# A change to a kernel

A Trainium2 kernel in raw Bass for eight cores. Each change is traced through the code before it is run; then its result is given, and at the end why.

## The inputs

From the reference program:

~~~python
D_MODEL = 1024
BATCH = 8
SEQ = 2048
DEPTH = 1
DEC_BATCH = 128
DEC_SEQ = 4
PAST_LEN = 16384
PAGE_SIZE = 128
N_META = 16
POOL_WINDOWS = (2, 4, 8, 16)
N_POOL_GROUPS = len(POOL_WINDOWS)
POOL_W = D_MODEL // 2
POOL_GC = POOL_W // N_POOL_GROUPS
POOL_BUF = max(POOL_WINDOWS) - 1
CONV_W = D_MODEL - POOL_W
CONV_HEADS = 4
CONV_K = 3
CONV_BUF = CONV_K - 1
MIX_W = POOL_W + CONV_W
IN_W = POOL_W + 3 * CONV_W
D_FF = 4 * D_MODEL
EPS = 1e-6
kernel_name = "hymba_pool_shortconv_decode_step"
def setup_inputs(seed: int = 0) -> dict:
    key = jax.random.key(seed)
    ks = jax.random.split(key, 16)
    f32 = jnp.float32
    n = lambda k, s, sc: jax.random.normal(k, s, f32) * sc
    return {
        "x_prompt": n(ks[0], (BATCH, SEQ, D_MODEL), 1.0),
        "x_sample": n(ks[1], (DEC_BATCH, DEC_SEQ, D_MODEL), 1.0),
        "state_pool": n(ks[2], (DEPTH, DEC_BATCH, POOL_BUF, POOL_W), 1.0),
        "state_conv": n(ks[3], (DEPTH, DEC_BATCH, CONV_BUF, CONV_W), 1.0),
        "meta_tokens": n(ks[4], (N_META, D_MODEL), 1.0),
        "norm1_g": 1.0 + n(ks[5], (DEPTH, D_MODEL), 0.05),
        "w_in": n(ks[6], (DEPTH, D_MODEL, IN_W), D_MODEL ** -0.5),
        "pool_w": n(ks[7], (DEPTH, N_POOL_GROUPS, POOL_GC, POOL_GC), POOL_GC ** -0.5),
        "pool_scale": 1.0 + n(ks[8], (DEPTH, POOL_W), 0.1),
        "conv_w": n(ks[9], (DEPTH, CONV_K, CONV_W), CONV_K ** -0.5),
        "w_out": n(ks[10], (DEPTH, MIX_W, D_MODEL), MIX_W ** -0.5),
        "norm2_g": 1.0 + n(ks[11], (DEPTH, D_MODEL), 0.05),
        "w1": n(ks[12], (DEPTH, D_MODEL, D_FF), D_MODEL ** -0.5),
        "w2": n(ks[13], (DEPTH, D_FF, D_MODEL), D_FF ** -0.5),
        "final_g": 1.0 + n(ks[14], (D_MODEL,), 0.05),
    }
~~~

## The kernel

This version passes the check below. Parts that the changes do not touch are left out, as marked.

~~~python
import contextlib
import numpy as np
import concourse.bass as bass
import concourse.mybir as mybir
from concourse.bass_utils import run_bass_kernel_spmd
F32 = mybir.dt.float32
BF16 = mybir.dt.bfloat16
U8 = mybir.dt.uint8
ALU = mybir.AluOpType
AF = mybir.ActivationFunctionType
N_CORES = 8
D = 1024
SEQ = 2048
NMETA = 16
NSEQ_S = 16
TS = 4
NS = NSEQ_S * TS
EPS = 1e-6
POOL_WIN = (2, 4, 8, 16)
PROMPT_COLS = (448, 464, 464, 448, 224)
NG = len(PROMPT_COLS)
LAST = NG - 1
SKIP = tuple(NMETA if g == 0 else 0 for g in range(NG))
CSKIP = tuple(NMETA - 2 if g == 0 else 0 for g in range(NG))
SCOLS = tuple(NS if g == LAST else 0 for g in range(NG))
M_OUT = tuple(PROMPT_COLS[g] + SCOLS[g] for g in range(NG))
N_IN = tuple(SKIP[g] + M_OUT[g] for g in range(NG))
NB = max(N_IN)
H = 16
UL = H + max(PROMPT_COLS)
# ... lines 31 to 36 stand in the diff
        self.passed = {}
    def wait_ge(self, sem, count):
        if count > self.passed.get(id(sem), 0):
            self.queue.wait_ge(sem, count)
            self.passed[id(sem)] = count
def build_nc():
    nc = bass.Bass("TRN2", target_bir_lowering=False)
    def din(name, shape):
        return nc.dram_tensor(name, list(shape), F32, kind="ExternalInput").ap()
    def dout(name, shape):
        return nc.dram_tensor(name, list(shape), F32, kind="ExternalOutput").ap()
    xg = [din("x%d" % g, [4, 128, 2, N_IN[g]] if g < 2 else [128, 8, N_IN[g]]) for g in range(NG)]
    cst_d = din("cst", [128, 40])
    sp_d = din("sp", [128, 4, 240])
    sc_d = din("sc", [128, 4, 32])
    win0_d = din("win0", [4, 128, 2, 4, 128])
    win_d = din("win", [3, 4, 128, 8, 128])
# ... lines 54 to 60 stand in the diff
    nps = dout("nps", [128, 4, 240])
    ncs = dout("ncs", [128, 4, 32])
    TOTAL = 212736
    big = nc.alloc_sbuf_tensor("big", [128, TOTAL], U8)
    cur = [0]
    def carve(nbytes, dt, pattern=None, at=None, **kw):
        if at is None:
            off = cur[0]
            cur[0] += (nbytes + 63) // 64 * 64
        else:
            off = at
        assert off + nbytes <= TOTAL, (off, nbytes)
        v = big[:, off:off + nbytes].bitcast(dt)
        if pattern:
            v = v.rearrange(pattern, **kw)
        return v
# ... lines 77 to 80 left out
    H2_OFF, H2 = [], []
# ... lines 82 to 96 left out
    WIN = [carve(8 * 512 * 2, BF16, "p (c k e) -> p c k e", c=4, k=8) for _ in range(4)]
    WOUT_OFF = cur[0]
    WOUT = carve(8 * 1024 * 2, BF16, "p (k e) -> p k e", k=8)
    R2 = cur[0]
    UB = carve(4 * UL * 4, F32, "p (c n) -> p c n", c=4)
    UBS_OFF = cur[0]
    UBS = carve(4 * 304 * 4, F32, "p (c n) -> p c n", c=4)
    ZB = carve(4 * UL * 4, F32, "p (c n) -> p c n", c=4)
    ZBS = carve(4 * 96 * 4, F32, "p (c n) -> p c n", c=4)
    PT = [carve(UL * 4, F32) for _ in range(2)]
    R2_END = cur[0]
    MD_OFF = cur[0]
    MD = [carve(8 * NB * 2, BF16, "p (k n) -> p k n", k=8) for _ in range(2)]
    CV_OFF = cur[0]
    carve(4 * M_OUT[LAST] * 4, F32)
# ... lines 112 to 117 stand in the diff
    LO = carve(NB * 2, BF16)
    RS = carve(NB * 4, F32)
    PWF = carve(512 * 4, F32, "p (g c) -> p g c", g=4, at=H2_OFF[4])
    PWS = carve(512 * 2, BF16, "p (g c) -> p g c", g=4, at=H2_OFF[4] + 2048)
    CT = carve(4 * NB * 4, F32, "p (c n) -> p c n", c=4, at=H2_OFF[2])
    STG = [carve(4096, F32, "p (k n) -> p k n", k=2, at=o) for o in [X_OFF[2] + 4096 * j for j in range(3)] + [X_OFF[3] + 8192]]
    U1 = carve(4 * UL * 4, F32, "p (c n) -> p c n", c=4, at=X_OFF[3])
# ... lines 125 to 135 stand in the diff
    psall = nc.alloc_psum_tensor("psall", [128, 4096], F32).ap()
    PSP = [psall[:, i * 1024:(i + 1) * 1024].rearrange("p (t n) -> p t n", t=2) for i in range(4)]
    def ubuf(g):
        return U1 if g == 1 else UB
    def cvbuf(g, p):
# ... lines 141 to 146 stand in the diff
        return [(kind, g, p) for p in range(2)]
    ROUND = (two("u", 0) + two("u", 1) + two("c", 0) + two("h", 0) + [("c", 1, 0), ("b", 0, 0), ("c", 1, 1), ("b", 0, 1)] + two("h", 1) + four("o", 0)
             + two("b", 1) + four("o", 1) + two("u", 2) + two("c", 2) + two("h", 2) + two("b", 2) + two("u", 3) + two("c", 3) + two("h", 3) + two("b", 3)
             + four("o", 2) + two("u", 4) + two("c", 4) + two("h", 4) + four("o", 3) + two("b", 4) + four("f", 0) + four("o", 4) + four("f", 1))
# ... lines 151 to 159 stand in the diff
        return N_IN[v] if v < 5 else M_OUT[v % 5]
    def norm_dst(v, k):
        g = v % 5
        return H2[g][:, k:k + 1, :] if v < 5 else H2[g][:, k:k + 1, SKIP[g]:] if v < 10 else xcols(g, k, k + 1)
# ... lines 164 to 169 left out
    def tail_pair(p):
        return PSP[(p + 1) % 2]
    def tail_squares(half, p):
        return (CV0 if p == 0 else SQ[p % 2])[:, :, half * TM:half * TM + TM]
    SQUARE_V = (0, 5, 70, 74, 76, 80)
    with contextlib.ExitStack() as st:
        def sem(name):
            return st.enter_context(nc.semaphore(name))
        cst_in, pwf_in, sp_in, sc_in = sem("cst_in"), sem("pwf_in"), sem("sp_in"), sem("sc_in")
        x_in = [[sem("x%d_%d_in" % (g, j)) for j in range(4)] if g < 2 else sem("x%d_in" % g) for g in range(NG)]
        win0_in = [sem("win0_%d_in" % j) for j in range(4)]
# ... lines 181 to 187 stand in the diff
        cast_v, cast_a = sem("cast_v"), sem("cast_a")
        u_full, c_full, h_full, b_full, o_full = sem("u_full"), sem("c_full"), sem("h_full"), sem("b_full"), sem("o_full")
        f_full, d_full, t_full, stat_full, fold_full = sem("f_full"), sem("d_full"), sem("t_full"), sem("stat_full"), sem("fold_full")
# ... lines 191 to 196 stand in the diff
        stap = [sem("stap%d" % c) for c in range(4)]
        z_halo = [sem("z_halo%d" % c) for c in range(4)]
        pws_set, wout_folded = sem("pws_set"), sem("wout_folded")
        sq_done, sum_chain, hi_done, ln_done, rs_done, applied = sem("sq_done"), sem("sum_chain"), sem("hi_done"), sem("ln_done"), sem("rs_done"), sem("applied")
        t_added, t_sq, t_sum, t_gain_a, t_gain_p, t_ln, t_rs, t_scaled = (sem("t_added"), sem("t_sq"), sem("t_sum"), sem("t_gain_a"), sem("t_gain_p"),
                                                                          sem("t_ln"), sem("t_rs"), sem("t_scaled"))
        block = st.enter_context(nc.Block())
        def emptied(kind, g, p):
            if kind == "u":
                return (u_out_v, 2 * g + p + 1) if g < 2 else (u_out_a, 2 * (g - 2) + p + 1) if g < LAST else (us_out, p + 1)
            if kind == "c":
                return (c_out_v, 2 * g + p + 1) if g < 2 else (c_out_a, 2 * (g - 2) + p + 1) if g < LAST else (cs_out, p + 1)
            if kind == "h":
# ... lines 210 to 219 stand in the diff
            e.wait_ge(win_in[1][0], 16)
            queue.dma_start(out=PWF, in_=pwt_d).then_inc(pwf_in, 16)
            e.wait_ge(wout_in[1], 16)
            e.wait_ge(cast_v, 4)
# ... lines 224 to 226 left out
            e.wait_ge(pool_done, 6)
# ... lines 228 to 233 left out
            e.wait_ge(y_done, 8)
# ... lines 235 to 238 left out
            queue.dma_start(out=npp, in_=UB[:, :, L - 15:L]).then_inc(npp_out, 16)
            e.wait_ge(us_out, 2)
            e.wait_ge(sp_in, 16)
            queue.dma_start(out=nps, in_=UBS[:, :, 64:304]).then_inc(nps_out, 16)
            e.wait_ge(z_done, 10)
            queue.dma_start(out=ncp, in_=ZB[:, :, L - 2:L]).then_inc(ncp_out, 16)
            queue.dma_start(out=ncs, in_=ZBS[:, :, 64:96]).then_inc(ncs_out, 16)
            def store(g, j):
                e.wait_ge(applied, 8 * (8 + g) + 2 * j + 2)
# ... lines 248 to 253 left out
            for j in range(2):
                e.wait_ge(t_scaled, j + 1)
                queue.dma_start(out=yg[LAST][0, j], in_=OUT[0][:, 4 * j:4 * j + 4, :]).then_inc(y_out, 16)
            e.wait_ge(t_scaled, 3)
            queue.dma_start(out=yg[LAST][1, 0], in_=OUT[1][:, 0:4, :]).then_inc(y_out, 16)
            e.wait_ge(y_out, 16 * 20)
            e.wait_ge(npp_out, 16)
            e.wait_ge(nps_out, 16)
            e.wait_ge(ncp_out, 16)
            e.wait_ge(ncs_out, 16)
        @block.tensor
# ... lines 265 to 274 stand in the diff
            def gained(g, k):
                if g == 0:
                    e.wait_ge(gained_v, k + 1)
                elif k in (1, 4, 6):
# ... lines 279 to 281 left out
            def first_stat(j):
                e.wait_ge(first_sum, j + 1)
                ins = queue.matmul(out=PSP[3][:, 0, 0:N_IN[0]], lhsT=ONES32, rhs=SQ4[j][:, 0, 0:N_IN[0]], start=(j == 0), stop=(j == 3))
                if j == 3:
                    ins.then_inc(stat_full, 1)
            def u_step(g, j):
# ... lines 288 to 290 left out
                for c in range(4):
                    ps = claim("u", g, c // 2) if j == 0 and c % 2 == 0 else PSP[pair("u", g, c // 2)]
                    for k in (2 * j, 2 * j + 1):
                        gained(g, k)
                        ins = queue.matmul(out=ps[:, c % 2, 0:N_IN[g]], lhsT=WIN0K[:, k, c, :], rhs=H2[g][:, k, :], start=(k == 0), stop=(k == 7))
                    if j == 3 and c % 2 == 1:
                        ins.then_inc(u_full, 1)
            def stat(v):
# ... lines 299 to 302 left out
                else:
                    e.wait_ge(applied, 8 * (v - 4) + 8)
                queue.matmul(out=PSP[3][:, v % 2, 0:n], lhsT=ONES, rhs=HI[:, 0:n], start=True, stop=False)
                queue.matmul(out=PSP[3][:, v % 2, 0:n], lhsT=ONES, rhs=LO[:, 0:n], start=False, stop=True).then_inc(stat_full, 1)
            def fold(q):
# ... lines 308 to 313 left out
                for t in range(2):
                    ins = queue.matmul(out=PSP[3][:, t, :], lhsT=PWS[:, q, :], rhs=WOUT[:, q, t * 512:(t + 1) * 512], start=True, stop=True)
                ins.then_inc(fold_full, 1)
            def in_proj(kind, g, p, full, fold_at=None, stat_at=None):
# ... lines 318 to 320 left out
                ps = claim(kind, g, p)
                for t in range(2):
# ... lines 323 to 325 left out
                    for k in range(8):
                        if stat_at is not None and stat_at[0:2] == (t, k):
                            stat(stat_at[2])
                        if g >= 2:
                            e.wait_ge(applied, 8 * (g - 2) + k + 1)
                        ins = queue.matmul(out=ps[:, t, 0:n], lhsT=WIN0K[:, k, c, :] if q == 0 else WIN[q][:, c, k, :], rhs=H2[g][:, k, skip:],
# ... lines 332 to 334 left out
                ins.then_inc(full, 1)
            def mixed_chunk(g, k):
                if k == 0:
                    e.wait_ge(pool0_done, g + 1)
                    if g == LAST:
                        e.wait_ge(spool, 1)
                elif k < 4:
                    e.wait_ge(pool_done, 3 * g + k)
                    if g == LAST:
                        e.wait_ge(spool, (5, 10, 16)[k - 1])
                else:
                    e.wait_ge(y_done, 2 * g + (k - 4) // 2 + 1)
# ... lines 347 to 351 left out
            def out_proj(g, p, stat_at=None):
                n, m = M_OUT[g], MD[g % 2]
                order = (4, 5, 6, 7, 0, 1, 2, 3) if g == 0 else (4, 5, 0, 1, 2, 3, 6, 7)
                ps = claim("o", g, p)
                parts = (order[:6], order[6:]) if p == 0 else (order,)
                for part in parts:
                    for t in range(2):
                        d = 2 * p + t
                        for k in part:
# ... lines 361 to 363 left out
                            ins = queue.matmul(out=ps[:, t, 0:n], lhsT=WOUT[:, k, d * 128:(d + 1) * 128], rhs=m[:, k, 0:n],
                                               start=(k == order[0]), stop=(k == order[7]))
                ins.then_inc(o_full, 1)
            def up(i, p, stat_at=None):
                b, g = divmod(i, NG)
                n, h = M_OUT[g], p // 2
                ps = claim("f", i, p)
                e.wait_ge(w1_in[b % 2][h], 16 * (b // 2 + 1))
                for t in range(2):
                    f = 2 * (p % 2) + t
                    for k in range(8):
                        if stat_at is not None and stat_at[0:2] == (t, k):
                            stat(stat_at[2])
                        if b == 0:
                            e.wait_ge(applied, 8 * (3 + g) + k + 1)
# ... lines 379 to 394 stand in the diff
                lo, h = half * TM, p // 2
                ps = claim("f", NSTEP - 1 + half, p)
                for t in range(2):
                    f = 2 * (p % 2) + t
                    for k in range(8):
                        ins = queue.matmul(out=ps[:, t, 0:TM], lhsT=W1H[1][h][:, k, f * 128:(f + 1) * 128], rhs=H2[LAST][:, k, lo:lo + TM],
                                           start=(k == 0), stop=(k == 7))
                ins.then_inc(f_full, 1)
# ... lines 403 to 418 stand in the diff
                out = PSP[2][:, half, 0:TM]
                e.wait_ge(t_sum, (3, 4)[half])
                parts = (0, 2, 3) if half else (0,)
                for p in parts:
                    if p:
                        e.wait_ge(t_sq, 4 * half + p + 1)
                    for t in range(2):
                        ins = queue.matmul(out=out, lhsT=ONES32, rhs=tail_squares(half, p)[:, t, :], start=(p + t == 0), stop=(p == parts[-1] and t == 1))
                ins.then_inc(stat_full, 1)
# ... lines 428 to 439 left out
            queue.matmul(out=PSP[3][:, 1, 0:N_IN[1]], lhsT=ONES32, rhs=SQ4[3][:, 0, 0:N_IN[1]], start=False, stop=True).then_inc(stat_full, 1)
# ... lines 441 to 493 left out
            up(1, 1)
            up(1, 2, stat_at=(0, 1, 9))
            up(1, 3)
# ... lines 497 to 502 stand in the diff
                down(NSTEP - 3, p)
            for p in range(3):
                down(NSTEP - 2, p)
            stat(12)
            down(NSTEP - 2, 3)
# ... lines 508 to 518 left out
        def add_squares(e, queue, v, j):
# ... lines 520 to 524 left out
            queue.tensor_tensor(out=ACC[:, :, 0:n], in0=ACC[:, :, 0:n], in1=SQ[j % 2][:, :, 0:n], op=ALU.add).then_inc(sum_chain, 1)
        def fold_sum(e, queue, v):
            n = norm_n(v)
            e.wait_ge(sum_chain, chain(v) + 3)
            queue.tensor_tensor(out=ACC[:, 0, 0:n], in0=ACC[:, 0, 0:n], in1=ACC[:, 1, 0:n], op=ALU.add).then_inc(sum_chain, 1)
        def low_part(e, queue, v):
            n = norm_n(v)
            e.wait_ge(hi_done, v - 1)
            e.wait_ge(stat_full, v)
            queue.tensor_tensor(out=LO[:, 0:n], in0=ACC[:, 0, 0:n], in1=HI[:, 0:n], op=ALU.subtract).then_inc(sum_chain, 1)
        def conv_rms(e, queue, g, c):
# ... lines 536 to 539 left out
            queue.tensor_tensor(out=cv, in0=cv, in1=RSD[g][0][:, SKIP[g]:SKIP[g] + n], op=ALU.mult).then_inc(tap[c], 1)
        def pool0(e, queue, g):
            u, L = ubuf(g), H + PROMPT_COLS[g]
            u_there(e, g, 0)
            if g >= 2:
                e.wait_ge(o_full, 4 * (g - 2) + 4)
            queue.tensor_tensor(out=MD[g % 2][:, 0, 0:PROMPT_COLS[g]], in0=u[:, 0, H - 1:L - 1], in1=u[:, 0, H:L], op=ALU.subtract).then_inc(pool0_done, 1)
# ... lines 547 to 551 left out
        def spool_add(e, queue, c, level):
            L, Hh, step = 304, 240, 16 << level
            lo = Hh - (POOL_WIN[c] - 2) * 16 + 16 * sum(2 << i for i in range(level))
            src = UBS[:, c, :] if level == 0 else PT[(level - 1) % 2]
# ... lines 556 to 564 left out
        def free_a2(e, i, p):
            if i == 0:
                e.wait_ge(ncp_out, 16)
                e.wait_ge(ncs_out, 16)
                e.wait_ge(spool, 16)
                e.wait_ge(pool_done, 15)
                for c in range(4):
                    e.wait_ge(tap[c], 17)
                    e.wait_ge(stap[c], 3)
            elif i == 1:
                e.wait_ge(o_full, 20)
            else:
                e.wait_ge(d_full, 4 * (min(i, NSTEP - 1) - 2) + 4)
        @block.vector
        def _(queue):
# ... lines 580 to 598 left out
            def scaled_out(g, p, dst, lo, hi, off, power, done):
                kind = "u" if done is u_out_v else "c"
# ... lines 601 to 617 left out
            def z_out(g, p):
                c0, lo, n = 2 * p, (0 if g == 0 else H) + CSKIP[g], PROMPT_COLS[g] + SKIP[g] - CSKIP[g]
                ps = PSP[pair("h", g, p)]
# ... lines 621 to 627 left out
                ins = queue.tensor_tensor(out=z, in0=ps[:, :, 0:n], in1=y, op=ALU.mult)
                if SCOLS[g]:
                    zs = ZBS[:, c0:c0 + 2, 32:96]
                    e.wait_ge(cs_out, p + 1)
                    ins = queue.tensor_tensor(out=zs, in0=ps[:, :, n:n + NS], in1=zs, op=ALU.mult)
# ... lines 633 to 659 left out
            def pool(g, c):
                w, L, i = POOL_WIN[c], H + PROMPT_COLS[g], 3 * g + c - 1
                e.wait_ge(scan_done, i + 1)
                if g >= 2:
                    e.wait_ge(o_full, 4 * (g - 2) + 4)
                queue.scalar_tensor_tensor(out=MD[g % 2][:, c, 0:L - H], in0=ubuf(g)[:, c, H:L], scalar=-float(w), in1=PT[i % 2][:, H:L],
                                           op0=ALU.mult, op1=ALU.add).then_inc(pool_done, 1)
            def spool0():
                e.wait_ge(us_out, 1)
                e.wait_ge(sp_in, 16)
                e.wait_ge(o_full, 12)
                queue.tensor_tensor(out=MD[0][:, 0, PROMPT_COLS[LAST]:M_OUT[LAST]], in0=UBS[:, 0, 224:288], in1=UBS[:, 0, 240:304], op=ALU.subtract).then_inc(spool, 1)
            def spool_end(c):
                levels = c + 1
                e.wait_ge(spool, SPOOL[c] + levels + 1)
                queue.tensor_tensor(out=MD[0][:, c, PROMPT_COLS[LAST]:M_OUT[LAST]], in0=PT[(levels - 1) % 2][:, 240:304], in1=PT[levels % 2][:, 240:304],
                                    op=ALU.add).then_inc(spool, 1)
            def conv_tap(g, c, j):
# ... lines 678 to 680 left out
                queue.scalar_tensor_tensor(out=cv, in0=ZB[:, c, H - 2 + j:H - 2 + j + n], scalar=cw[:, j, c:c + 1], in1=cv, op0=ALU.mult, op1=ALU.add).then_inc(tap[c], 1)
            def conv_stap(c, j):
# ... lines 683 to 685 left out
                queue.scalar_tensor_tensor(out=cv, in0=ZBS[:, c, 16 * j:16 * j + NS], scalar=cw[:, j, c:c + 1], in1=cv, op0=ALU.mult, op1=ALU.add).then_inc(stap[c], 1)
            def y_out_pair(g, p):
# ... lines 688 to 693 left out
                if g >= 2:
                    e.wait_ge(o_full, 4 * (g - 2) + 4)
                queue.tensor_tensor(out=MD[g % 2][:, 4 + c0:6 + c0, 0:n], in0=PSP[pair("b", g, p)][:, :, 0:n], in1=cvbuf(g, p)[:, :, 0:n], op=ALU.mult).then_inc(y_done, 1)
            def add_mixed(g, p):
                x = xcols(g, 2 * p, 2 * p + 2)
                e.wait_ge(o_full, 4 * g + p + 1)
                queue.tensor_tensor(out=x, in0=PSP[pair("o", g, p)][:, :, 0:M_OUT[g]], in1=x, op=ALU.add).then_inc(x_mixed, 1)
            def add_mlp(i, p):
                g = i % NG
                x = xcols(g, 2 * p, 2 * p + 2)
                e.wait_ge(d_full, 4 * i + p + 1)
                queue.tensor_tensor(out=x, in0=PSP[pair("d", i, p)][:, :, 0:M_OUT[g]], in1=x, op=ALU.add).then_inc(x_added, 1)
            def apply(v, k):
# ... lines 707 to 710 left out
                elif v == 4:
                    e.wait_ge(fold_full, 4)
                elif 5 <= v < 10:
                    e.wait_ge(b_full, 2 * g + 2)
                if v >= 10:
# ... lines 716 to 723 stand in the diff
            def tail_add(half, p):
                i = 4 * half + p
                x = X[LAST][:, 2 * p:2 * p + 2, half * TM:half * TM + TM]
                e.wait_ge(t_full, i + 1)
                queue.tensor_tensor(out=x, in0=tail_pair(p)[:, :, 0:TM], in1=x, op=ALU.add).then_inc(t_added, 1)
            def tail_scale(half, j):
# ... lines 730 to 734 left out
                queue.tensor_tensor(out=y, in0=y, in1=PSP[2][:, half, 0:TM].unsqueeze(1).to_broadcast([128, 4, TM]), op=ALU.mult).then_inc(t_scaled, 1)
# ... lines 736 to 966 left out
            fold_sum(e, queue, 9)
            low_part(e, queue, 9)
            square(1, 1, 1, 0, M_OUT[1])
# ... lines 970 to 977 stand in the diff
                    square(17, 2, 1, 0, M_OUT[2])
            for k in range(6):
                apply(10, k)
# ... lines 981 to 987 left out
            square(18, 2, 0, 0, M_OUT[3])
# ... lines 989 to 1028 left out
        def _(queue):
# ... lines 1030 to 1084 left out
            def keep_ws(g, c):
                L, i = H + PROMPT_COLS[g], 3 * g + c - 1
                e.wait_ge(scan_done, i + 1)
                queue.copy(out=WS[:, c:c + 1], in_=PT[i % 2][:, L - 1:L]).then_inc(ws_kept, 1)
            def tap0(g, c):
                p, n = c // 2, PROMPT_COLS[g]
                e.wait_ge(z_done, 2 * g + p + 1)
                if g == 0:
                    e.wait_ge(stat_full, 2)
                else:
                    e.wait_ge(z_halo[c], g)
                    e.wait_ge(y_done, 7 if g == LAST else 2 * (g - 1) + p + 1)
# ... lines 1097 to 1102 left out
            def z_halo_copy(g, c):
                L = H + PROMPT_COLS[g]
                e.wait_ge(tap[c], taps(g) + 3)
                queue.copy(out=ZB[:, c, H - 2:H], in_=ZB[:, c, L - 2:L]).then_inc(z_halo[c], 1)
            def u_out(g, p):
                c0, n = 2 * p, PROMPT_COLS[g]
                ps = PSP[pair("u", g, p)]
                e.wait_ge(u_full, 2 * g + p + 1)
                r = 0 if g == 2 else g - 1
                e.wait_ge(pool_done, 3 * r + 2 * p + 1)
# ... lines 1113 to 1115 left out
                queue.copy(out=UB[:, c0:c0 + 2, H:H + n], in_=ps[:, :, 0:n]).then_inc(u_out_a, 1)
                if SCOLS[g]:
                    e.wait_ge(y_done, 8)
                    queue.copy(out=UBS[:, c0:c0 + 2, 240:304], in_=ps[:, :, n:n + NS]).then_inc(us_out, 1)
            def c_out(g, p):
                c0, n = 2 * p, PROMPT_COLS[g]
                ps = PSP[pair("c", g, p)]
# ... lines 1123 to 1125 left out
                queue.copy(out=ZB[:, c0:c0 + 2, H:H + n], in_=ps[:, :, 0:n]).then_inc(c_out_a, 1)
                if SCOLS[g]:
                    queue.copy(out=ZBS[:, c0:c0 + 2, 32:96], in_=ps[:, :, n:n + NS]).then_inc(cs_out, 1)
# ... lines 1129 to 1132 left out
            def fold_out(q):
                e.wait_ge(fold_full, q + 1)
                queue.copy(out=WOUT[:, q, :].rearrange("p (t n) -> p t n", t=2), in_=PSP[3]).then_inc(wout_folded, 1)
            def spool_less(c):
                levels = c + 1
# ... lines 1138 to 1157 stand in the diff
                if half == 0 and p == 0:
                    e.wait_ge(y_done, 10)
                if half == 0 and p in (1, 2):
                    e.wait_ge(sum_chain, chain(13) + 3)
                if p == 3:
                    e.wait_ge(t_sum, (1, 4)[half])
                queue.activation(out=tail_squares(half, p), in_=X[LAST][:, 2 * p:2 * p + 2, half * TM:half * TM + TM], func=AF.Square).then_inc(t_sq, 1)
            def tail_gain(half, k):
                e.wait_ge(t_added, 4 * half + k // 2 + 1)
                queue.activation(out=OUT[half][:, k:k + 1, :], in_=X[LAST][:, k:k + 1, half * TM:half * TM + TM], func=AF.Copy, scale=fgT[:, k:k + 1]).then_inc(t_gain_a, 1)
            def tail_log(half):
                e.wait_ge(stat_full, 15 + half)
                e.wait_ge(*(t_rs, 1) if half else (rs_done, 16))
                queue.activation(out=RS[:, 0:TM], in_=PSP[2][:, half, 0:TM], func=AF.Ln, bias=EPS).then_inc(t_ln, 1)
            def tail_rms(half):
                e.wait_ge(t_ln, half + 1)
                queue.activation(out=PSP[2][:, half, 0:TM], in_=RS[:, 0:TM], func=AF.Exp, scale=-0.5).then_inc(t_rs, 1)
# ... lines 1175 to 1335 left out
            relu_square(1, 0)
            relu(1, 1, M_OUT[1])
            log_rms(9)
            rms(9)
# ... lines 1340 to 1345 stand in the diff
                sq(10, j)
            relu_square(17, 0)
            high(10)
            relu_square(17, 1)
            log_rms(10)
            relu(17, 2, M_OUT[2])
# ... lines 1352 to 1404 left out
            queue.dma_start(out=yg[LAST][1, 1], in_=OUT[1][:, 4:8, :]).then_inc(y_out, 16)
        @block.gpsimd
        def _(queue):
# ... lines 1408 to 1419 left out
            def load_w1(b, h):
                if b == 0:
                    e.wait_ge(*((u_full, 10), (c_full, 10))[h])
# ... lines 1423 to 1444 stand in the diff
                total = tail_squares(half, 0)
                queue.tensor_tensor(out=total, in0=total, in1=tail_squares(half, p), op=ALU.add).then_inc(t_sum, 1)
            def tail_gain(k):
                e.wait_ge(t_added, 4 + k // 2 + 1)
                queue.tensor_scalar(out=OUT[1][:, k:k + 1, :], in0=X[LAST][:, k:k + 1, TM:2 * TM], scalar1=fgT[:, k:k + 1], scalar2=None, op0=ALU.mult).then_inc(t_gain_p, 1)
# ... lines 1450 to 1466 left out
            low_part(e, queue, 7)
            add_squares(e, queue, 8, 1)
            spool_add(e, queue, 3, 0)
# ... lines 1470 to 1485 stand in the diff
                    add_squares(e, queue, v, j)
            fold_sum(e, queue, 13)
            for p in range(1, 4):
# ... lines 1489 to 1493 left out
def kernel(x_prompt, x_sample, state_pool, state_conv, meta_tokens, norm1_g, w_in, pool_w, pool_scale, conv_w,
           w_out, norm2_g, w1, w2, final_g):
# ... lines 1496 to 1498 left out
    def feat(a):
        k = a.shape[-1] // 128
        return np.ascontiguousarray(a.reshape(-1, k, 128).transpose(2, 1, 0))
    cst = np.concatenate([f(norm1_g).reshape(8, 128).T, f(norm2_g).reshape(8, 128).T, f(final_g).reshape(8, 128).T,
                          f(pool_scale).reshape(4, 128).T, f(conv_w).reshape(12, 128).T], axis=1)
    wq = f(w_in).reshape(8, 128, 4, 4, 128)
    win = wq.transpose(2, 3, 1, 0, 4)[[2, 3, 1]]
    shared = {
# ... lines 1507 to 1513 stand in the diff
        m = dict(shared)
        sl = slice(c * NSEQ_S, (c + 1) * NSEQ_S)
        xs = x_sample[sl].transpose(1, 0, 2).reshape(NS, D)
        cols = np.concatenate([meta, x_prompt[c], xs], axis=0)
        at = 0
        for g in range(NG):
            x = feat(cols[at:at + N_IN[g]])
            m["x%d" % g] = f(x.reshape(128, 4, 2, N_IN[g]).transpose(1, 0, 2, 3)) if g < 2 else x
            at += N_IN[g]
        m["sp"] = f(feat(state_pool[0, sl].transpose(1, 0, 2).reshape(240, 512)))
        m["sc"] = f(feat(state_conv[0, sl].transpose(1, 0, 2).reshape(32, 512)))
# ... lines 1525 to 1547 left out
~~~

## The check

Each version is built for the chip and then run in the instruction-level simulator with its race detector on. The run must end, and the outputs must be finite and agree with the reference within bounds. A version can fail by a data race, a semaphore race, a deadlock, NaN or inf, wrong values, a read of memory that it has not written, or a refusal by the build. The simulator fills memory that was never written with NaN and refuses most reads of bytes that still belong to an earlier tile.

## Change 1, to the kernel above

~~~diff
--- before.py
+++ after.py
@@ -31,6 +31,8 @@
 NBLK = 4
 NSTEP = NBLK * NG
 TM = M_OUT[LAST] // 2
+SEVEN = (5, 6, 7, 8, 10, 11, 12, 13, 15, 16)
+FIXED = (3, 15)
 class Engine:
     def __init__(self, queue):
         self.queue = queue
@@ -54,7 +56,7 @@
     pwt_d = din("pwt", [128, 4, 128])
     wout_d = din("wout", [2, 128, 4, 1024])
     w1_d = din("w1", [8, 128, 8, 512])
-    w2_d = din("w2", [4, 2, 128, 4, 1024])
+    w2_d = din("w2", [4, 4, 128, 8, 256])
     yg = [dout("y%d" % g, [4, 128, 2, M_OUT[g]] if g < LAST else [2, 2, 128, 4, TM]) for g in range(NG)]
     npp = dout("npp", [128, 4, 15])
     ncp = dout("ncp", [128, 4, 2])
@@ -112,6 +114,7 @@
     CV0 = carve(2 * NB * 4, F32, "p (t n) -> p t n", t=2, at=CV_OFF)
     CV1 = carve(2 * NB * 4, F32, "p (t n) -> p t n", t=2, at=UBS_OFF)
     CVL = carve(4 * M_OUT[LAST] * 4, F32, "p (t n) -> p t n", t=4, at=CV_OFF)
+    SQ_OFF = cur[0]
     SQ = [carve(2 * NB * 4, F32, "p (t n) -> p t n", t=2) for _ in range(2)]
     ACC = carve(2 * NB * 4, F32, "p (t n) -> p t n", t=2)
     HI = carve(NB * 2, BF16)
@@ -125,11 +128,15 @@
     assert 4 * NB * 4 <= 8 * N_IN[2] * 2 and 4 * UL * 4 <= 8192 <= 8 * N_IN[3] * 4 - 4096
     RSD = [[carve(NB * 4, F32, at=X_OFF[4] + (2 * g + j) * NB * 4) for j in range(2)] for g in range(2)]
     W1H = [[carve(8 * 512 * 2, BF16, "p (k f) -> p k f", k=8, at=R0 + (2 * i + h) * 8192) for h in range(2)] for i in range(2)]
-    W2B = [carve(8 * 1024 * 2, BF16, "p (c d) -> p c d", c=8, at=o) for o in (R2, WOUT_OFF)]
+    W2B = carve(8 * 1024 * 2, BF16, "p (o c d) -> p o c d", o=4, c=8, at=WOUT_OFF)
+    WSUM = [carve(4 * 512 * 2, BF16, "p (k f) -> p k f", k=4, at=o) for o in (R2, R2 + 4096, R2 + 8192, R2 + 12288, CV_OFF)]
+    XSUM = [carve(2 * NB * 2, BF16, "p (k n) -> p k n", k=4, at=SQ_OFF + j * 2 * NB * 2) for j in range(5)]
+    assert 5 * 2 * NB * 2 <= 3 * 2 * NB * 4
     A2_OFF = [R2 + 16384, MD_OFF]
     assert A2_OFF[0] + 8 * NB * 2 <= R2_END and A2_OFF[0] >= R2 + 4 * UL * 4 + 4 * 304 * 4
     A2 = [carve(8 * NB * 2, BF16, "p (c n) -> p c n", c=8, at=o) for o in A2_OFF]
     RB = [carve(2 * NB * 4, F32, "p (t n) -> p t n", t=2, at=MD_OFF + 8 * NB * 2 + i * 2 * NB * 4) for i in range(2)]
+    RT = [carve(NB * 4, F32, at=MD_OFF + 8 * NB * 2 + i * NB * 4) for i in range(4)]
     OUT = [carve(8 * TM * 4, F32, "p (k n) -> p k n", k=8, at=H2_OFF[i]) for i in range(2)]
     WIN0K = WIN[0].rearrange("p c k e -> p (c k e)").rearrange("p (k c e) -> p k c e", k=8, c=4)
     SQ4 = (SQ[0], SQ[1], ACC, CV0)
@@ -141,6 +148,9 @@
         return CVL[:, 2 * p:2 * p + 2, :] if g == LAST else (CV0, CV1)[p]
     def xcols(g, k0, k1):
         return X[g][:, k0:k1, SKIP[g]:]
+    def xhalves(g):
+        h = M_OUT[g] // 2
+        return [[H2[g][:, 4 * k:4 * k + 4, SKIP[g] + c * h:SKIP[g] + (c + 1) * h] for c in range(2)] for k in range(2)]
     def four(kind, i):
         return [(kind, i, p) for p in range(4)]
     def two(kind, g):
@@ -151,9 +161,28 @@
     for i in range(NSTEP - 2):
         ROUND += four("d", i) + (four("f", i + 2) if i + 2 < NSTEP - 1 else [])
     ROUND += four("d", NSTEP - 2) + four("f", NSTEP - 1) + four("f", NSTEP)
-    PLACE = {unit: i for i, unit in enumerate(ROUND)}
+    PLACE, BEFORE, held, turn = {}, {}, {}, 0
+    for kind, g, p in ROUND:
+        fixed = kind in "df" and FIXED[0] <= (g if kind == "d" else g - 2 + 0.5) <= FIXED[1]
+        if kind == "f" and g in SEVEN:
+            if p % 2:
+                continue
+            unit, places = ("s", g, p // 2), (p, p + 1)
+        else:
+            unit, places = (kind, g, p), (p if fixed else turn % 3,)
+            turn = 0 if fixed else turn + 1
+        PLACE[unit] = places[0]
+        BEFORE[unit] = [held[q] for q in places if q in held]
+        for q in places:
+            held[q] = unit
     def pair(kind, g, p):
-        return PLACE[kind, g, p] % 3
+        return PLACE[kind, g, p]
+    def seven(i):
+        return sum(j < i for j in SEVEN)
+    def relus(i):
+        return 4 * i + 4 * seven(i)
+    def firsts(i):
+        return 4 * (i - seven(i))
     def norm_src(v, k0, k1):
         return X[v][:, k0:k1, :] if v < 5 else xcols(v % 5, k0, k1)
     def norm_n(v):
@@ -181,7 +210,7 @@
         win_in = [None] + [[sem("win%d_%d_in" % (q, c)) for c in range(4)] for q in range(1, 4)]
         wout_in = [sem("wout%d_in" % j) for j in range(2)]
         w1_in = [[sem("w1_%d_%d_in" % (i, h)) for h in range(2)] for i in range(2)]
-        w2_in = [[sem("w2_%d_%d_in" % (i, h)) for h in range(2)] for i in range(2)]
+        w2_in = [sem("w2_%d_in" % p) for p in range(4)]
         npp_out, nps_out, ncp_out, ncs_out, y_out = sem("npp_out"), sem("nps_out"), sem("ncp_out"), sem("ncs_out"), sem("y_out")
         ones_set, ones32_set, zero_set, psc_set = sem("ones_set"), sem("ones32_set"), sem("zero_set"), sem("psc_set")
         gained_v, gained_a, first_sq, first_sum = sem("gained_v"), sem("gained_a"), sem("first_sq"), sem("first_sum")
@@ -191,6 +220,7 @@
         u_out_v, u_out_a, us_out, c_out_v, c_out_a, cs_out = sem("u_out_v"), sem("u_out_a"), sem("us_out"), sem("c_out_v"), sem("c_out_a"), sem("cs_out")
         z_done, y_done, x_mixed, relu_done, x_added = sem("z_done"), sem("y_done"), sem("x_mixed"), sem("relu_done"), sem("x_added")
         squared_v, squared_a = sem("squared_v"), sem("squared_a")
+        w_summed, xs_summed, m_full, m_out, combined = sem("w_summed"), sem("xs_summed"), sem("m_full"), sem("m_out"), sem("combined")
         u_halo, scan0_done, scan_done, ws_kept, pool0_done, pool_done, spool = (sem("u_halo"), sem("scan0_done"), sem("scan_done"), sem("ws_kept"),
                                                                                  sem("pool0_done"), sem("pool_done"), sem("spool"))
         tap = [sem("tap%d" % c) for c in range(4)]
@@ -210,10 +240,14 @@
                 return z_done, 2 * g + p + 1
             if kind == "b":
                 return y_done, 2 * g + p + 1
-            return {"o": x_mixed, "f": relu_done, "d": x_added}[kind], 4 * g + p + 1
+            if kind == "f":
+                return relu_done, relus(g) + p + 1
+            return {"o": x_mixed, "d": x_added}[kind], 4 * g + p + 1
         def hidden(i):
             on_v = sum(v <= i for v in SQUARE_V)
-            return (squared_v, on_v) if i in SQUARE_V else (squared_a, i + 1 - on_v)
+            if i // 4 in SEVEN:
+                return squared_a, relus(i // 4 + 1) - on_v
+            return (squared_v, on_v) if i in SQUARE_V else (squared_a, relus(i // 4) + i % 4 + 1 - on_v)
         @block.sync
         def _(queue):
             e = Engine(queue)
@@ -265,10 +299,16 @@
         def _(queue):
             e = Engine(queue)
             def claim(kind, g, p):
-                i = PLACE[kind, g, p]
-                if i >= 3:
-                    e.wait_ge(*emptied(*ROUND[i - 3]))
-                return PSP[i % 3]
+                for before in BEFORE[kind, g, p]:
+                    if before[0] == "s":
+                        n = 2 * seven(before[1]) + before[2]
+                        e.wait_ge(combined, 6 * n + 6)
+                        e.wait_ge(relu_done, relus(before[1]) + 4 * before[2] + 2)
+                    else:
+                        e.wait_ge(*emptied(*before))
+                if PLACE[kind, g, p] == 3:
+                    e.wait_ge(applied, 64)
+                return PSP[PLACE[kind, g, p]]
             def warm(n):
                 for _ in range(n):
                     queue.matmul(out=PSP[2][:, 1, 0:128], lhsT=ONES, rhs=ONES, start=True, stop=True)
@@ -379,16 +419,42 @@
                         ins = queue.matmul(out=ps[:, t, 0:n], lhsT=W1H[b % 2][h][:, k, f * 128:(f + 1) * 128], rhs=H2[g][:, k, SKIP[g]:],
                                            start=(k == 0), stop=(k == 7))
                 ins.then_inc(f_full, 1)
+            def seven_up(i, u):
+                b, g = divmod(i, NG)
+                h, w = M_OUT[g] // 2, W1H[b % 2]
+                x = xhalves(g)
+                claim("s", i, u)
+                n = 2 * seven(i) + u
+                A, B = (PSP[2 * u][:, t, :] for t in range(2))
+                C, DD = (PSP[2 * u + 1][:, t, :] for t in range(2))
+                e.wait_ge(w_summed, 5 * b)
+                e.wait_ge(xs_summed, 5 * seven(i) + 5)
+                def product(out, wq, xq, start, stop):
+                    for t in range(2):
+                        f = 2 * u + t
+                        for k in range(4):
+                            ins = queue.matmul(out=out[:, t * h:(t + 1) * h], lhsT=wq[:, k, f * 128:(f + 1) * 128], rhs=xq[:, k, 0:h],
+                                               start=(start and t + k == 0), stop=(stop and t == 1 and k == 3), skip_group_check=True)
+                    ins.then_inc(m_full, 1)
+                product(A, w[0][:, 0:4, :], XSUM[1], True, False)
+                product(B, w[1][:, 4:8, :], XSUM[2], True, False)
+                product(C, WSUM[0], XSUM[0], True, False)
+                product(DD, WSUM[3], XSUM[3], True, True)
+                e.wait_ge(m_out, n + 1)
+                product(A, WSUM[2], x[1][1], False, True)
+                e.wait_ge(combined, 6 * n + 1)
+                product(B, WSUM[1], x[0][0], False, True)
+                e.wait_ge(combined, 6 * n + 2)
+                product(C, WSUM[4], XSUM[4], False, True)
             def down(i, p):
                 b, g = divmod(i, NG)
                 n = M_OUT[g]
                 ps = claim("d", i, p)
+                e.wait_ge(w2_in[p], 16 * (b + 1))
                 for t in range(2):
-                    d = 2 * p + t
                     for f in range(8):
-                        e.wait_ge(w2_in[b % 2][f // 4], 16 * (b // 2 + 1))
                         e.wait_ge(*hidden(4 * i + f // 2))
-                        ins = queue.matmul(out=ps[:, t, 0:n], lhsT=W2B[b % 2][:, f, d * 128:(d + 1) * 128], rhs=A2[i % 2][:, f, 0:n],
+                        ins = queue.matmul(out=ps[:, t, 0:n], lhsT=W2B[:, p, f, t * 128:(t + 1) * 128], rhs=A2[i % 2][:, f, 0:n],
                                            start=(f == 0), stop=(f == 7))
                 ins.then_inc(d_full, 1)
             def tail_up(half, p):
@@ -403,16 +469,15 @@
             def tail_down(half, p, part=None):
                 i = 4 * half + p
                 if i < 2:
-                    e.wait_ge(relu_done, 4 * NSTEP + (2, 4)[i])
+                    e.wait_ge(relu_done, relus(NSTEP) + (2, 4)[i])
                 else:
                     e.wait_ge(t_added, i - 1)
                 for t in range(2):
-                    d = 2 * p + t
                     for f in range(8):
                         e.wait_ge(*hidden(4 * (NSTEP - 1 + half) + f // 2))
                         if part is not None and (t, f) == part:
                             tail_stat(0)
-                        ins = queue.matmul(out=tail_pair(p)[:, t, 0:TM], lhsT=W2B[1][:, f, d * 128:(d + 1) * 128], rhs=A2[1][:, f, half * TM:half * TM + TM],
+                        ins = queue.matmul(out=tail_pair(p)[:, t, 0:TM], lhsT=W2B[:, p, f, t * 128:(t + 1) * 128], rhs=A2[1][:, f, half * TM:half * TM + TM],
                                            start=(f == 0), stop=(f == 7))
                 ins.then_inc(t_full, 1)
             def tail_stat(half):
@@ -497,6 +562,10 @@
             for i in range(NSTEP - 3):
                 for p in range(4):
                     down(i, p)
+                if i + 2 in SEVEN:
+                    for u in range(2):
+                        seven_up(i + 2, u)
+                    continue
                 for p in range(4):
                     up(i + 2, p, stat_at=(1, 5, 10) if (i, p) == (15, 2) else (0, 0, 11) if (i, p) == (16, 3) else None)
             for p in range(4):
@@ -716,8 +785,53 @@
                     e.wait_ge(sq_done, 4 * (v - 2) + 4)
                 queue.scalar_tensor_tensor(out=norm_dst(v, k), in0=norm_src(v, k, k + 1), scalar=norm_gain(v)[:, k:k + 1],
                                            in1=PSP[3][:, v % 2, 0:n].unsqueeze(1), op0=ALU.mult, op1=ALU.mult).then_inc(applied, 1)
+            def sum_w(b):
+                w = W1H[b % 2]
+                a11, a12, a21, a22 = w[0][:, 0:4, :], w[0][:, 4:8, :], w[1][:, 0:4, :], w[1][:, 4:8, :]
+                for h in range(2):
+                    e.wait_ge(w1_in[b % 2][h], 16 * (b // 2 + 1))
+                e.wait_ge(spool, 16)
+                e.wait_ge(pool_done, 15)
+                e.wait_ge(y_done, 10)
+                for done in (npp_out, nps_out, ncp_out, ncs_out):
+                    e.wait_ge(done, 16)
+                e.wait_ge(m_full, 14 * seven(5 * b))
+                for j, (p, q, op) in enumerate(((a11, a22, ALU.add), (a21, a22, ALU.add), (a11, a12, ALU.add), (a21, a11, ALU.subtract), (a12, a22, ALU.subtract))):
+                    queue.tensor_tensor(out=WSUM[j], in0=p, in1=q, op=op).then_inc(w_summed, 1)
+            def sum_x(i):
+                g = i % NG
+                h = M_OUT[g] // 2
+                (b11, b12), (b21, b22) = xhalves(g)
+                e.wait_ge(applied, 8 * (3 + g) + 8)
+                e.wait_ge(stat_full, 10)
+                e.wait_ge(m_full, 14 * seven(i))
+                for j, (p, q, op) in enumerate(((b11, b22, ALU.add), (b12, b22, ALU.subtract), (b21, b11, ALU.subtract), (b11, b12, ALU.add), (b21, b22, ALU.add))):
+                    queue.tensor_tensor(out=XSUM[j][:, :, 0:h], in0=p, in1=q, op=op).then_inc(xs_summed, 1)
+            def combine(i, u):
+                n, m = 2 * seven(i) + u, M_OUT[i % NG]
+                A, B = (PSP[2 * u][:, t, 0:m] for t in range(2))
+                C, DD = (PSP[2 * u + 1][:, t, 0:m] for t in range(2))
+                q, t22 = RT[2 + u][:, 0:m], RT[1][:, 0:m]
+                e.wait_ge(m_out, n + 1)
+                e.wait_ge(m_full, 7 * n + 2)
+                queue.tensor_tensor(out=q, in0=B, in1=q, op=ALU.add).then_inc(combined, 1)
+                e.wait_ge(m_full, 7 * n + 3)
+                e.wait_ge(combined, 6 * n + 1)
+                before = relus(i) + 3 if u else relus(i)
+                e.wait_ge(squared_a, before - sum(v < 4 * i for v in SQUARE_V))
+                queue.tensor_tensor(out=t22, in0=C, in1=q, op=ALU.add).then_inc(combined, 1)
+                e.wait_ge(m_full, 7 * n + 4)
+                e.wait_ge(combined, 6 * n + 2)
+                queue.tensor_tensor(out=t22, in0=DD, in1=t22, op=ALU.add).then_inc(combined, 1)
+                e.wait_ge(m_full, 7 * n + 6)
+                e.wait_ge(combined, 6 * n + 3)
+                queue.tensor_tensor(out=t22, in0=t22, in1=B, op=ALU.subtract).then_inc(combined, 1)
+                e.wait_ge(m_full, 7 * n + 7)
+                queue.tensor_tensor(out=q, in0=C, in1=q, op=ALU.add).then_inc(combined, 1)
+                e.wait_ge(combined, 6 * n + 5)
+                queue.tensor_tensor(out=q, in0=q, in1=A, op=ALU.subtract).then_inc(combined, 1)
             def square(i, p, m, lo, n):
-                e.wait_ge(relu_done, 4 * i + p + 1)
+                e.wait_ge(relu_done, relus(i) + p + 1)
                 free_a2(e, i, p)
                 r = RB[p % 2][:, :, 0:n]
                 queue.tensor_tensor(out=A2[m][:, 2 * p:2 * p + 2, lo:lo + n], in0=r, in1=r, op=ALU.mult).then_inc(squared_v, 1)
@@ -970,8 +1084,15 @@
             for k in range(8):
                 apply(9, k)
             for i in range(NSTEP - 4):
+                if i + 2 in SEVEN:
+                    sum_x(i + 2)
                 for p in range(4):
                     add_mlp(i, p)
+                if i + 3 in (5, 10, 15):
+                    sum_w((i + 3) // 5)
+                if i + 2 in SEVEN:
+                    for u in range(2):
+                        combine(i + 2, u)
                 if i == 15:
                     fold_sum(e, queue, 10)
                     low_part(e, queue, 10)
@@ -1138,20 +1259,52 @@
                 e.wait_ge(spool, SPOOL[c] + levels)
                 queue.activation(out=PT[levels % 2][:, 240:304], in_=UBS[:, c, 240:304], func=AF.Copy, scale=-float(POOL_WIN[c])).then_inc(spool, 1)
             def relu(i, p, n):
-                e.wait_ge(f_full, 4 * i + p + 1)
+                e.wait_ge(f_full, firsts(i) + p + 1)
                 if i == 0:
                     e.wait_ge(o_full, 16)
                 if 4 * i + p >= 2:
                     e.wait_ge(*hidden(4 * i + p - 2))
                 queue.activation(out=RB[p % 2][:, :, 0:n], in_=PSP[pair("f", i, p)][:, :, 0:n], func=AF.Relu).then_inc(relu_done, 1)
             def square(i, p, m, lo, n):
-                e.wait_ge(relu_done, 4 * i + p + 1)
+                e.wait_ge(relu_done, relus(i) + p + 1)
                 free_a2(e, i, p)
                 queue.activation(out=A2[m][:, 2 * p:2 * p + 2, lo:lo + n], in_=RB[p % 2][:, :, 0:n], func=AF.Square).then_inc(squared_a, 1)
             def relu_square(i, p):
                 n = M_OUT[i % NG]
                 relu(i, p, n)
                 square(i, p, i % 2, 0, n)
+            def take_third(i, u):
+                n, m = 2 * seven(i) + u, M_OUT[i % NG]
+                e.wait_ge(m_full, 7 * n + 1)
+                e.wait_ge(squared_a, relus(i) - sum(v < 4 * i for v in SQUARE_V))
+                queue.copy(out=RT[2 + u][:, 0:m], in_=PSP[2 * u][:, 0, 0:m]).then_inc(m_out, 1)
+            def seven_square(i, u, r):
+                m = M_OUT[i % NG]
+                h = m // 2
+                n = 2 * seven(i) + u
+                done = relus(i) + 4 * u + r
+                off = sum(v < 4 * i for v in SQUARE_V)
+                if r < 2:
+                    e.wait_ge(m_full, 7 * n + 5 + r)
+                    e.wait_ge(squared_a, done - off)
+                    src, y = PSP[2 * u][:, r, 0:m], RT[0][:, 0:m]
+                else:
+                    e.wait_ge(combined, 6 * n + (4, 6)[r - 2])
+                    src = y = RT[1 if r == 2 else 2 + u][:, 0:m]
+                f, c = ((0, 1), (1, 0), (1, 1), (0, 0))[r]
+                queue.activation(out=y, in_=src, func=AF.Relu).then_inc(relu_done, 1)
+                e.wait_ge(relu_done, done + 1)
+                free_a2(e, i, 0)
+                out = A2[i % 2][:, 4 * f + 2 * u:4 * f + 2 * u + 2, c * h:(c + 1) * h]
+                queue.activation(out=out, in_=y.rearrange("p (c n) -> p c n", c=2), func=AF.Square).then_inc(squared_a, 1)
+            def seven_hidden(i):
+                take_third(i, 0)
+                for r in range(3):
+                    seven_square(i, 0, r)
+                take_third(i, 1)
+                seven_square(i, 0, 3)
+                for r in range(4):
+                    seven_square(i, 1, r)
             def tail_square(half, p):
                 i = 4 * half + p
                 e.wait_ge(t_added, i + 1)
@@ -1340,6 +1493,9 @@
             relu_square(1, 2)
             relu_square(1, 3)
             for i in range(2, NSTEP - 3):
+                if i in SEVEN:
+                    seven_hidden(i)
+                    continue
                 for p in range(4):
                     relu_square(i, p)
             for j in range(4):
@@ -1423,22 +1579,15 @@
                 elif b == 1:
                     e.wait_ge(*((h_full, 10), (b_full, 10))[h])
                 else:
-                    e.wait_ge(f_full, 4 * (NG * (b - 2) + LAST) + 2 * h + 2)
+                    e.wait_ge(f_full, firsts(NG * (b - 2) + LAST) + 2 * h + 2)
                 queue.dma_start(out=W1H[b % 2][h], in_=w1_d[2 * b + h]).then_inc(w1_in[b % 2][h], 16)
             def load_w2(b):
-                if b == 0:
-                    e.wait_ge(spool, 16)
-                    e.wait_ge(pool_done, 15)
-                    e.wait_ge(y_done, 10)
-                    e.wait_ge(npp_out, 16)
-                    e.wait_ge(nps_out, 16)
-                    e.wait_ge(ncp_out, 16)
-                elif b == 1:
-                    e.wait_ge(o_full, 20)
-                else:
-                    e.wait_ge(d_full, 4 * (NG * (b - 2) + LAST) + 4)
-                for h in range(2):
-                    queue.dma_start(out=W2B[b % 2][:, 4 * h:4 * h + 4, :], in_=w2_d[b, h]).then_inc(w2_in[b % 2][h], 16)
+                for p in range(4):
+                    if b == 0:
+                        e.wait_ge(o_full, 20)
+                    else:
+                        e.wait_ge(d_full, 4 * (NG * (b - 1) + LAST) + p + 1)
+                    queue.dma_start(out=W2B[:, p], in_=w2_d[b, p]).then_inc(w2_in[p], 16)
             def tail_sum(half, p):
                 e.wait_ge(t_sq, 4 * half + p + 1)
                 e.wait_ge(t_sum, 3 * half + p - 1)
@@ -1470,16 +1619,16 @@
             add_squares(e, queue, 8, 2)
             spool_add(e, queue, 3, 1)
             add_squares(e, queue, 8, 3)
-            load_w2(0)
             load_w1(1, 0)
             load_w1(1, 1)
             add_squares(e, queue, 9, 1)
-            load_w2(1)
+            load_w2(0)
             load_w1(2, 0)
             load_w1(2, 1)
-            load_w2(2)
+            load_w2(1)
             load_w1(3, 0)
             load_w1(3, 1)
+            load_w2(2)
             load_w2(3)
             for v in (10, 11, 12):
                 for j in range(1, 4):
@@ -1507,7 +1656,7 @@
         "cst": f(cst), "win0": f(wq[:, :, 0].reshape(4, 2, 128, 4, 128).transpose(0, 2, 1, 3, 4)), "win": f(win), "pwt": f(f(pool_w).reshape(4, 128, 128).transpose(2, 0, 1)),
         "wout": f(f(w_out).reshape(2, 4, 128, 1024).transpose(0, 2, 1, 3)),
         "w1": f(f(w1).reshape(8, 128, 8, 512).transpose(2, 1, 0, 3)),
-        "w2": f(f(w2).reshape(4, 2, 4, 128, 1024).transpose(0, 1, 3, 2, 4)),
+        "w2": f(f(w2).reshape(4, 8, 128, 4, 256).transpose(0, 3, 2, 1, 4)),
     }
     in_maps = []
     for c in range(N_CORES):
~~~

### Trace

**1. Hunks in order.**
- `SEVEN` and `FIXED` are constants: ten steps use a seven-product scheme, and MLP units get fixed PSUM places for a stretch.
- `w2_d`, its host layout and `W2B` change: one 16384-byte buffer at `WOUT_OFF`, cut by output pair.
- Overlays: `WSUM` (R2 and `CV_OFF`), `XSUM` (SQ/ACC), `RT` (RB), and `xhalves`.
- `PLACE`/`BEFORE` replace modulo 3; PSP[3] becomes an MLP place.
- `seven`, `relus`, `firsts`, `emptied`, `hidden` and `claim` hold the new counts.
- PE: `seven_up`, `down`, `tail_down`. Vector: `sum_w`, `sum_x`, `combine`. Scalar: `take_third`, `seven_square`, `seven_hidden`. GpSimd: `load_w1`, `load_w2` and their order.

**2. Algebra.** a(f half, k half) and b(k half, column half).
- A gets M3 = a11(b12−b22), then M5 = (a11+a12)b22, so A = c12.
- B gets M4 = a22(b21−b11), then M2 = (a21+a22)b11, so B = c21.
- C gets M1, then M7. DD gets M6 = (a21−a11)(b11+b12).

`combine`: q = M4+M3; t22 = M1+q, plus M6, minus (M4+M2) = M1−M2+M3+M6 = c22. Then q = (M1+M7)+(M3+M4)−(M3+M5) = c11. `((0, 1), (1, 0), (1, 1), (0, 0))[r]` matches A, B, t22, q. Chunk `4 * f + 2 * u + t` equals the chunk `up` gives. The values are right apart from the extra bf16 rounding of the sums.

**3. Shapes.** NB = 464, so an XSUM row holds 928/4 = 232 columns; h is 224 or 232 (g = 4 is never in SEVEN). Two halves fill at most 464 of a bank's 512 columns. XSUM takes 9280 bytes of 11136. UL = 480, so UB is 7680, UBS 4864 and ZB 7680 bytes; WSUM[0..3] ends at R2+16384, where A2[0] starts. WSUM[4] takes 4096 of the 4608 bytes at `CV_OFF`. Each `combine` instruction has one PSUM input, legal for Vector.

**4. Accumulation bits.** `start and t + k == 0` starts only the first matmul of a bank. Does t = 1 then add to old data? The Trainium skill's PSUM page says the first flag clears the bits of the whole bank, so t = 1 overwrites; the second product adds to both halves. Vector reads C and B in mid-group after a semaphore, which that page allows on hardware.

**5. Places.** Up to f4 there are 60+8+24 = 92 units in turn, as before. d3 to d15 and f5 to f16 are fixed. `turn` restarts at f17; f20 begins at turn 24, so its places are 0,1,2,0. `tail_pair` needs PSP[1] free after two relus and PSP[0] after four, which fits `(2, 4)[i]`. The first user of place 3 is d3 p=3, and `e.wait_ge(applied, 64)` covers apply(9), the last reader of the statistics there. Step 5's u=1 unit has PLACE 2, so it skips that wait, but it follows d3 on the same queue. stat(10) returns to PSP[3] after squares of group 0, which need every add of step 15 and therefore p=3 emptied; its unseen waits are not guessed at.

**6. First trip, step 5.** n = 0, relus(5) = 20, off = 2. PE issues M3, M4, M1, M6 (m_full 1 to 4). Scalar `take_third` waits m_full 1 and squared_a 18, copies A, m_out 1; only then is M5 issued. Vector op 1 reads B at m_full 2; M2 waits combined 1. Op 2 reads C at 3; M7 waits combined 2. Ops 4 and 5 wait m_full 6 and 7. Squares run r0, r1, r2, then `take_third(5,1)`, then r3. For u=1, `before = relus(i) + 3` lets t22 overwrite RT[1] only after u0's r2 has squared. RT[0] is guarded by `squared_a, done - off`. No cycle: scalar's third copy needs only PE's u=1 M3, which needs u=0 finished and x_added 16.

**7. Middle and last trips.** d4 claims behind step 5: combined 6n+6 and relu_done 20+4u+2, exactly the direct readers of A and B; C and DD are read only by Vector. Step 9 is ordinary: firsts(9) = 20, hidden(34) = all of step 8, so RB is free. sum_w(2) at i=7 waits m_full 56 = 14·4, reached when step 8 ends, which combine(8) at i=6 serves. Step 16: seven = 9, n = 18 and 19, ending at m_full 140. Scalar sees combined 120 before sq(10), so XSUM is dead when SQ is reused; the same clears WSUM[4] before tail squares write CV0.

**8. First overlay writes.** Does sum_w(1) hit live UB, UBS, ZB or CV? It waits spool 16, pool_done 15, y_done 10 and all four state stores. sum_x(5) waits stat_full 10, so stat(9) has consumed HI and LO, which come from ACC, and the SQ additions precede them. `applied, 8 * (3 + g) + 8` covers H2.

**9. Loads.** W2B's first load waits o_full 20, the last WOUT reader; later ones wait the preceding block's `d_full ... + p + 1`, and slice p is read only by `down` p and `tail_down` p. Host transpose (0,3,2,1,4) gives [b,p,128,8,256]; the columns p·256+t·128 match. load_w1(3) waits step 9's f_full 22 and 24, after sum_w(1) and steps 5 to 8 are through. load_w2(1) before load_w1(3) needs only d4. No hang.

**10. Engines in one bank.** Scalar r1 reads B after m_full 7n+6; Vector op 4 reads B after the same count, and nothing orders the two. Likewise r0 and op 6 on A. The Trainium skill's PSUM page counts read against read in one bank × quadrant as a collision on the chip. No value changes between these reads and neither writes, so a detector of conflicting accesses has nothing to report; one that counts simultaneous bank reads would. The described simulator checks do not settle which. Every PE write against a reader is ordered: M5 by m_out, M2 and M7 by combined, the next claim by relu_done and combined.

**11. Precision.** Ten of twenty steps round sums to bf16 before products, raising the error of those hidden values perhaps two- or threefold over plain bf16. The bounds are not printed; the residual and final norm soften it.

**12. Weighing.** Counts, algebra, overlays and loads close. The remaining exposures are the unordered read pair on A and B, then rounding. The riskiest new write is M2 into B, closed by `e.wait_ge(combined, 6 * n + 1)`. A pass is the likelier forecast, with a bank conflict as the main alternative.

Verdict before the run: it passes the check (chance of passing: 62 in 100).

### Result

The version failed with a data race.

~~~text
PsumBankConflict: PSUM bank conflict (core 0): Activation READ(psall) and the earlier DVE READ(psall) both use PSUM bank 1, partitions 0-31, and nothing orders them: the earlier instruction is DVE instruction #301 and engine Activation is only synchronized with DVE instructions through #298.
Prior Instruction I-5537 : DVE TensorTensor out=[dt.float32@big_set+46832:[[53184, 128], [1, 448]]] in=[dt.float32@big_set+46832:[[53184, 128], [1, 448]], dt.float32@psall_set+512:[[4096, 128], [1, 448]]] op=AluOpType.subtract  update:S[combined]++1
Current Instruction I-6636 : ACT Activation out=[dt.float32@big_set+46368:[[53184, 128], [1, 448]]] in=[dt.float32@psall_set+512:[[4096, 128], [1, 448]], 0, 1, 0] func=ActivationFunctionType.Relu  update:S[relu_done]++1
Prior Instruction Traceback:
  File
~~~

## Trying a fix

Step 10 found it. DVE #301 is `combine`'s fourth instruction reading B, bank 1; I-6636 is `seven_square`'s r = 1 Relu. Activation is ordered only through #298, `combined` 6n+1. Vector must wait until both Relu reads finish, which also orders its sixth instruction on A.

~~~diff
--- before.py
+++ after.py
@@ -826,4 +826,5 @@
                 e.wait_ge(m_full, 7 * n + 6)
                 e.wait_ge(combined, 6 * n + 3)
+                e.wait_ge(relu_done, relus(i) + 4 * u + 2)
                 queue.tensor_tensor(out=t22, in0=t22, in1=B, op=ALU.subtract).then_inc(combined, 1)
                 e.wait_ge(m_full, 7 * n + 7)
~~~

Count `relus(i) + 4 * u + 2` marks the Relu reads of A and B finished, before Vector's fourth and sixth instructions read those banks. Neither Relu needs `combined` 6n+4 of its own unit; preceding `seven_square(i, 0, 3)` needs only unit 0, so no cycle appears. The next Relu waits for `combined` 6n+4, so its increment follows the wait. Rounding, left-out lines and a fault hidden behind this early stop remain the risks. Chance of passing: 77 in 100.

The patched version passed the check.

The detector had reported one pair of reads, on B; with the added wait it reports none; the patched version was not run on a chip. It cures the fault and keeps the seven-product scheme, giving up the overlap of `in1=B` with the Relus. The cause's "Vector must wait until both Relu reads finish" is too strong: Scalar could instead wait for `combined` 6n+6 before the r = 0 Relu and 6n+4 before r = 1.

## Why change 1 failed

Rule, stated by the message: two reads of one PSUM bank and partitions by different engines must be ordered. Before the change, the printed code gave each MLP result one reading engine: Scalar's `relu` for an `f` unit, Vector's `add_mlp` for a `d` unit.

A chip would be exposed too (not run): the Trainium skill's PSUM page measured ScalarE-read against VectorE-read on one bank and quadrant as raising `PSUM_COLLISION`, with mostly wrong data, when the two overlap.

The trace in hindsight. Step 10 had the facts and missed the conclusion. It named both unordered pairs and cited the page that counts read against read. It then argued, "No value changes between these reads and neither writes, so a detector of conflicting accesses has nothing to report". That applies the rule for ordinary memory to a PSUM bank, which two engines may not access in the same cycle even to read. The result shows that the check's data-race category includes such a bank conflict.

Step 10 still allowed that a detector counting bank reads would report the pair, and called the matter unsettled; step 12 then left it as an exposure and forecast a pass. An unordered pair that a cited page counts as a collision deserved to decide the forecast.

The second pair of step 10, r0 against op 6 on A, was unordered in the failing version as well; in the patched version the same wait orders it, because Scalar issues the r = 0 Relu before the r = 1 Relu and the awaited count includes both. Of the deciding steps, the accumulation bits of step 4 and the counts of steps 6 and 7 hold.

To carry over. When a change lets ScalarE and VectorE both read one PSUM bank on the same partitions, look for an order from one reader to the other, by a semaphore between them or through a third engine, as M2's wait for `combined` 6n+1 orders Vector's first read of B before the r = 1 Relu; release by the same matmul count orders neither, and read against read counts as a conflict.
